# Hymba layer with differential attention, gated convolution, product-key experts and embedding gate

A Trainium2 kernel in Tile, and a series of changes to it. Each change is traced through the code, then its result is given.

The kernel runs one layer over 512 tokens: projections in split `F32R` pairs, differential attention, a 31-tap gated convolution, a product-key expert block, a gated embedding and a final norm. For the first 384 tokens the expert block is dense: `up` forms activations for each of 128 expert chunks, `gb` builds gate matrices through one-hot products, and the `c` loop accumulates six `psy` banks. The last 128 tokens gather their expert rows by indirect DMA in `sparse`. SBUF is a stack of pools on two sides, opened and released as the phases change. Tile's tracked dependencies order the engines and DMAs, and a slot is reused only after every access to its earlier tile.

## The inputs

The reference program's inputs, by name, type and shape:

~~~text
x: float32 [1, 512, 1024]
p: float32 [1, 1, 512, 256]
attn_norm_g: float32 [1, 1024]
w_in: float32 [1, 1024, 2560]
lambda_q1: float32 [1, 64]
lambda_k1: float32 [1, 64]
lambda_q2: float32 [1, 64]
lambda_k2: float32 [1, 64]
subln_g: float32 [1, 128]
conv_w: float32 [1, 31, 512]
conv_b: float32 [1, 512]
conv_ln_g: float32 [1, 512]
conv_ln_b: float32 [1, 512]
w_out: float32 [1, 1024, 1024]
ffn_norm_g: float32 [1, 1024]
peer_wq: float32 [1, 1024, 2048]
peer_keys: float32 [1, 2, 128, 128]
peer_u: float32 [1, 16384, 1024]
peer_v: float32 [1, 16384, 1024]
ple_norm_g: float32 [1, 1024]
ple_w_gate: float32 [1, 1024, 1024]
ple_w_proj: float32 [1, 256, 1024]
final_norm_g: float32 [1024]
~~~

## The kernel

This version passes the check below.

~~~python
import itertools
from contextlib import ExitStack
import numpy as np
import concourse.bass as bass
import concourse.tile as tile
from concourse import mybir
from concourse._compat import with_exitstack
F32 = mybir.dt.float32
F32R = mybir.dt.float32r
BF16 = mybir.dt.bfloat16
F16 = mybir.dt.float16
U32 = mybir.dt.uint32
I32 = mybir.dt.int32
AF = mybir.ActivationFunctionType
OP = mybir.AluOpType
AX = mybir.AxisListType
PSUM = bass.MemoryType.PSUM
S, D = 512, 1024
NT = S // 128
KT = D // 128
H, HD = 4, 64
TAPS = 31
NH, NK, TOPK = 8, 128, 16
HC = 2 * NH
NA = 3
TA = NA * 128
KEEP = 5
DIRECT = [c for c in range(8, 112) if c % 5 == 3]
GC = 8
GT = 32
NG = TA // GT
GB = 16
HG = 4
WARM = 12
MIX = 2
EMB = 8
FIRST, PER = 16, 3
ROWS = 4
ACT_EVERY = 3
GS = 16384.0
EPS = 1e-6
LAMBDA_INIT = 0.2
NEG = -3.0e38
def f32(ap):
    return ap.bitcast(F32)
@with_exitstack
def hymba_layer(ctx: ExitStack, tc: tile.TileContext, I, out):
    nc = tc.nc
    V, A, P, T = nc.vector, nc.scalar, nc.gpsimd, nc.tensor
    def load(dst, src):
        nc.sync.dma_start(dst, src)
    def split(src, hi, lo):
        A.activation(hi, src, AF.Copy)
        V.tensor_tensor(lo, src, f32(hi), op=OP.subtract)
    def mm3(ps, wh, wl, xh, xl, first, last):
        T.matmul(ps, wh, xh, start=first, stop=False)
        T.matmul(ps, wh, xl, start=False, stop=False)
        T.matmul(ps, wl, xh, start=False, stop=last)
    def rsqrt(pool, v, scale, E=V):
        shape = list(v.shape)
        a, y, w = (pool.tile(shape, F32, name="rsq%d" % i, bufs=2) for i in range(3))
        V.tensor_scalar(a, v, scale, EPS, op0=OP.mult, op1=OP.add)
        V.tensor_scalar(w.bitcast(I32), a.bitcast(I32), 1, None, op0=OP.logical_shift_right)
        V.tensor_scalar(y.bitcast(I32), w.bitcast(I32), -1.0, float(0x5F3759DF), op0=OP.mult, op1=OP.add)
        for _ in range(3):
            if shape[1] == 1:
                E.scalar_tensor_tensor(w, y, a, y, op0=OP.mult, op1=OP.mult)
            else:
                E.tensor_tensor(w, y, y, op=OP.mult)
                E.tensor_tensor(w, w, a, op=OP.mult)
            E.tensor_scalar(w, w, -0.5, 1.5, op0=OP.mult, op1=OP.add)
            E.tensor_tensor(y, y, w, op=OP.mult)
        return y
    const = ctx.enter_context(tc.tile_pool(name="const", bufs=1))
    def cload(name, shape, src, pool=None):
        t = (pool or att).tile(shape, F32, name=name)
        load(t, src)
        return t
    psf = tc.alloc_tile_pool(name="psf", bufs=6, space=PSUM)
    def bank():
        return psf.tile([128, 512], F32, name="bank")
    def bank2():
        return psf.tile([128, 512], F32, name="bank2", bufs=2)
    mid = tc.alloc_tile_pool(name="mid", bufs=1)
    cH = mid.tile([128, KT, S], F32R, name="cH")
    cL = mid.tile([128, KT, S], F32R, name="cL")
    cy = mid.tile([128, 4, S], F32, name="cy")
    att = tc.alloc_tile_pool(name="att", bufs=1, side="right")
    inp = tc.alloc_tile_pool(name="inp", bufs=1)
    ones = const.tile([128, 128], F32, name="ones")
    V.memset(ones, 1.0)
    eps = const.tile([128, 1], F32, name="eps")
    V.memset(eps, EPS)
    A.activation(att.tile([128, 1], F32, name="first"), eps, AF.Identity)
    warm = bank2()
    for _ in range(WARM):
        T.matmul(warm[:, 0:128], ones, ones, start=True, stop=True)
    g1 = cload("g1", [128, KT], I["g1"])
    xTs = []
    raw0, hi0, lo0 = (inp.tile([128, KT, 128], d, name=n, bufs=b) for d, n, b in ((F32, "wraw", 3), (F32R, "whi", 2), (F32R, "wlo", 2)))
    for k in range(KT):
        if k in (0, 2):
            load(raw0[:, 2 * k:2 * k + 4], I["w_in"][16, :, 2 * k:2 * k + 4])
        xT = inp.tile([128, S], F32, name="xT", bufs=3)
        load(xT, I["xT"][:, k])
        xTs.append(xT)
    aH = inp.tile([128, KT, S], F32R, name="aH")
    aL = inp.tile([128, KT, S], F32R, name="aL")
    for k in range(KT):
        if k in (0, 2):
            ks = slice(2 * k, 2 * k + 4)
            split(raw0[:, ks], hi0[:, ks], lo0[:, ks])
        A.activation(aH[:, k], xTs[k], AF.Identity, scale=g1[:, k:k + 1])
        V.scalar_tensor_tensor(aL[:, k], xTs[k], g1[:, k:k + 1], f32(aH[:, k]), op0=OP.mult, op1=OP.subtract)
    def weight(src, shape):
        raw = inp.tile(shape, F32, name="wraw", bufs=3)
        load(raw, src)
        hi = inp.tile(shape, F32R, name="whi", bufs=2)
        lo = inp.tile(shape, F32R, name="wlo", bufs=2)
        split(raw, hi, lo)
        return hi, lo
    def proj(i, w=None):
        hi, lo = w or weight(I["w_in"][i], [128, KT, 128])
        ps = bank()
        for k in range(KT):
            mm3(ps, hi[:, k], lo[:, k], aH[:, k], aL[:, k], k == 0, k == KT - 1)
        return ps
    PADW = TAPS - 1
    u = mid.tile([128, 4, PADW + S], F32, name="u")
    V.memset(u[:, :, 0:PADW], 0.0)
    qz = att.tile([128, H, 2, S], F32, name="qz")
    for h in range(H):
        P.memset(qz[64:128, h, 0], 0.0)
        P.memset(qz[0:64, h, 1], 0.0)
    kr = att.tile([128, H, S], F32, name="kr")
    vn = att.tile([128, NT, S], F32, name="vn")
    pgs = proj(12 + 4, (hi0, lo0))
    ident = cload("ident", [128, 128], I["ident"], const)
    iota = cload("iota", [128, 128], I["iota"].to_broadcast([128, 128]), const)
    convw = cload("convw", [128, 4, TAPS], I["convw"], mid)
    convb = cload("convb", [128, 4], I["convb"], mid)
    r1 = att.tile([128, S], F32, name="r1")
    ss = att.tile([128, NT, 2], F32, name="ss")
    for t in range(NT):
        for n in range(2):
            xt = inp.tile([128, S], F32, name="xT", bufs=3)
            load(xt, I["x"][t * 128:t * 128 + 128, n * S:n * S + S])
            A.activation(xt, xt, AF.Square, accum_out=ss[:, t, n:n + 1])
    rn = att.tile([128, NT], F32, name="rn")
    V.tensor_tensor(rn, ss[:, :, 0], ss[:, :, 1], op=OP.add)
    rn = rsqrt(att, rn, 1.0 / D)
    rp = bank2()
    for t in range(NT):
        rb = inp.tile([128, 128], F32, name="rb", bufs=2)
        A.activation(rb, ones, AF.Copy, scale=rn[:, t:t + 1])
        T.matmul(rp[:, t * 128:t * 128 + 128], rb, ident, start=True, stop=True)
    A.activation(r1, rp, AF.Copy)
    for ct in range(4):
        pg = pgs if ct == 0 else proj(12 + 4 + ct)
        sg = inp.tile([128, S], F32, name="sg", bufs=2)
        V.tensor_tensor(sg, pg, r1, op=OP.mult)
        A.activation(sg, sg, AF.Sigmoid)
        pv = proj(12 + ct)
        cvr = inp.tile([128, S], F32, name="cvr", bufs=2)
        V.tensor_tensor(cvr, pv, r1, op=OP.mult)
        V.tensor_tensor(u[:, ct, PADW:], cvr, sg, op=OP.mult)
    perm = cload("perm", [128, 128], I["perm"])
    cos = cload("cos", [128, S], I["cos"])
    sin = cload("sin", [128, S], I["sin"])
    cmask = cload("cmask", [128, 128], I["cmask"])
    clng = cload("clng", [128, 4], I["clng"], mid)
    clnb = cload("clnb", [128, 4], I["clnb"], mid)
    subg = cload("subg", [128, 1], I["subg"])
    lams = cload("lams", [128, 4, HD], I["lams"].to_broadcast([128, 4, HD]))
    maskb = att.tile([128, 128], BF16, name="maskb")
    identb = att.tile([128, 128], BF16, name="identb")
    A.activation(maskb, cmask, AF.Copy)
    A.activation(identb, ident, AF.Copy)
    V.tensor_tensor(cos, cos, r1, op=OP.mult)
    V.tensor_tensor(sin, sin, r1, op=OP.mult)
    lp = att.tile([128, 2, HD], F32, name="lp")
    lam = att.tile([128, 4], F32, name="lam")
    V.tensor_tensor(lp, lams[:, 0::2], lams[:, 1::2], op=OP.mult)
    V.tensor_reduce(lam[:, 0:2], lp, axis=AX.X, op=OP.add)
    A.activation(lam[:, 0:2], lam[:, 0:2], AF.Exp)
    V.tensor_tensor(lam[:, 2:3], lam[:, 1:2], lam[:, 0:1], op=OP.subtract)
    V.tensor_scalar(lam[:, 3:4], lam[:, 2:3], -LAMBDA_INIT, None, op0=OP.add)
    nlam = lam[:, 3:4]
    V.tensor_scalar(subg, subg, 1.0 - LAMBDA_INIT, None, op0=OP.mult)
    vps = [bank() for _ in range(NT)]
    for k2 in range(KT // 2):
        hi, lo = weight(I["w_v"][k2], [128, 2, S])
        for j in range(2):
            k = 2 * k2 + j
            for t in range(NT):
                sl = slice(t * 128, t * 128 + 128)
                mm3(vps[t], aH[:, k, sl], aL[:, k, sl], hi[:, j], lo[:, j], k == 0, k == KT - 1)
    for t in range(NT):
        A.activation(vn[:, t], vps[t], AF.Identity, scale=rn[:, t:t + 1])
    def qk(h):
        for isk in range(2):
            ps = proj(4 * isk + h)
            raw = inp.tile([128, S], F32, name="qraw", bufs=2)
            A.activation(raw, ps, AF.Copy, scale=1.0 if isk else HD ** -0.5)
            pp = bank2()
            T.matmul(pp, perm, raw, start=True, stop=True)
            rot = inp.tile([128, S], F32, name="rot", bufs=2)
            V.tensor_tensor(rot, pp, sin, op=OP.mult)
            V.tensor_tensor(raw, raw, cos, op=OP.mult)
            if isk:
                V.tensor_tensor(kr[:, h], raw, rot, op=OP.add)
            else:
                for c in range(2):
                    sl = slice(c * HD, c * HD + HD)
                    V.tensor_tensor(qz[sl, h, c], raw[sl], rot[sl], op=OP.add)
    zz = att.tile([128, H, NT, 5], F32, name="zz")
    obank, un = {}, {}
    def att_scores(h, t):
        W = (t + 1) * 128
        pr = []
        for c in range(2):
            ps = bank()
            T.matmul(ps[:, :W], qz[:, h, c, t * 128:W], kr[:, h, :W], start=True, stop=False)
            T.matmul(ps[:, t * 128:W], identb, maskb, start=False, stop=True)
            nm = att.tile([128, 1], F32, name="nm", bufs=8)
            V.tensor_reduce(nm, ps[:, :W], axis=AX.X, op=OP.max, negate=True)
            p = att.tile([128, S], F32, name="p%d" % c, bufs=MIX + 2)
            A.activation(p[:, :W], ps[:, :W], AF.Exp, bias=nm, accum_out=zz[:, h, t, c:c + 1])
            pr.append(p)
        un[h, t] = pr
    def att_mix(h, t):
        W = (t + 1) * 128
        z = zz[:, h, t]
        pr = un[h, t]
        V.reciprocal(z[:, 2:4], z[:, 0:2])
        V.tensor_scalar(z[:, 4:5], z[:, 3:4], z[:, 0:1], nlam, op0=OP.mult, op1=OP.mult)
        V.scalar_tensor_tensor(pr[0][:, :W], pr[1][:, :W], z[:, 4:5], pr[0][:, :W], op0=OP.mult, op1=OP.add)
        tp = bank()
        for kb in range(t + 1):
            T.transpose(tp[:, kb * 128:kb * 128 + 128], pr[0][:, kb * 128:kb * 128 + 128], ident)
        aT = att.tile([128, S], F32, name="aT", bufs=2)
        A.activation(aT[:, :W], tp[:, :W], AF.Copy)
        un[h, t] = aT
    def att_value(h, t):
        if t == 0:
            obank[h] = bank2()
        aT = un.pop((h, t))
        for kb in range(t + 1):
            T.matmul(obank[h][:, t * 128:t * 128 + 128], aT[:, kb * 128:kb * 128 + 128],
                     vn[:, kb, h * 128:h * 128 + 128], start=kb == 0, stop=kb == t)
        if t == NT - 1:
            sub_norm(h)
    ob = {}
    def sub_norm(h):
        osb = att.tile([128, NT, 128], F32, name="osb", bufs=2)
        of = att.tile([128, NT], F32, name="of", bufs=2)
        for t in range(NT):
            A.activation(osb[:, t], obank[h][:, t * 128:t * 128 + 128], AF.Square, scale=zz[:, h, t, 2:3], accum_out=of[:, t:t + 1])
        if h < H - 1:
            of = rsqrt(att, of, 1.0 / 128, P)
        else:
            A.activation(of, of, AF.Sqrt, bias=eps, scale=1.0 / 128)
            V.reciprocal(of, of)
        V.tensor_tensor(of, of, zz[:, h, :, 2], op=OP.mult)
        for t in range(NT):
            A.activation(osb[:, t], obank[h][:, t * 128:t * 128 + 128], AF.Copy, scale=of[:, t:t + 1])
        ob[h] = osb
    def head_out(h):
        tp = bank()
        for t in range(NT):
            T.transpose(tp[:, t * 128:t * 128 + 128], ob[h][:, t], ident)
        A.activation(cH[:, h], tp, AF.Identity, scale=subg)
        V.scalar_tensor_tensor(cL[:, h], tp, subg, f32(cH[:, h]), op0=OP.mult, op1=OP.subtract)
    emb = []
    def embed_load():
        pv, wv = (I[i].rearrange("(k p) n -> p k n", p=128) for i in ("pT", "wp"))
        for src in (pv, wv[:, :, 0:512], wv[:, :, 512:]):
            emb.append(inp.tile([128, KT, 128], F32, name="wraw", bufs=3).rearrange("p (k a) c -> p k (a c)", k=2))
            load(emb[-1], src)
    ed = tc.dram_tile([NT, 128, D], F32, name="e_spill")
    def embed(t, n):
        ps = bank()
        for k in range(2):
            T.matmul(ps, emb[0][:, k, t * 128:t * 128 + 128], emb[1 + n][:, k], start=k == 0, stop=k == 1)
        es = inp.tile([128, S], F32, name="cvr", bufs=2)
        A.activation(es, ps, AF.Copy)
        load(ed[t, :, n * 512:n * 512 + 512], es)
    units = [(h, t) for h in range(H) for t in range(NT)]
    qk(0)
    qk(1)
    for i in range(len(units) + MIX + 1):
        if i < len(units):
            h, t = units[i]
            att_scores(h, t)
            if t == NT - 1 and h + 2 < H:
                qk(h + 2)
        if 0 <= i - MIX < len(units):
            att_mix(*units[i - MIX])
        if 0 <= i - MIX - 1:
            h, t = units[i - MIX - 1]
            att_value(h, t)
            if t == 2 and h > 0:
                head_out(h - 1)
        if i == EMB:
            embed_load()
        if 0 <= i - EMB - 1 < 2 * NT:
            embed(*divmod(i - EMB - 1, 2))
    head_out(H - 1)
    inp.release()
    att.release()
    wop = tc.alloc_tile_pool(name="wop", bufs=1, reuse_waits="tile")
    woH, woL = [], []
    for k in range(KT):
        raw = wop.tile([128, D], F32, name="woraw", bufs=2)
        load(raw, I["w_out"][k * 128:(k + 1) * 128])
        woH.append(wop.tile([128, D], F32R, name="woH%d" % k))
        woL.append(wop.tile([128, D], F32R, name="woL%d" % k))
        split(raw, woH[k], woL[k])
    for ct in range(4):
        A.activation(cy[:, ct], u[:, ct, 0:S], AF.Identity, scale=convw[:, ct, 0:1], bias=convb[:, ct:ct + 1])
        for j in range(1, TAPS):
            V.scalar_tensor_tensor(cy[:, ct], u[:, ct, j:j + S], convw[:, ct, j:j + 1], cy[:, ct], op0=OP.mult, op1=OP.add)
    mean = bank2()
    for ct in range(4):
        T.matmul(mean, ones, cy[:, ct], start=ct == 0, stop=ct == 3)
    mu = wop.tile([128, S], F32, name="mu")
    A.activation(mu, mean, AF.Copy, scale=1.0 / 512)
    var = bank2()
    for ct in range(4):
        V.tensor_tensor(cy[:, ct], cy[:, ct], mu, op=OP.subtract)
        sq = wop.tile([128, S], F32, name="csq", bufs=2)
        A.activation(sq, cy[:, ct], AF.Square)
        T.matmul(var, ones, sq, start=ct == 0, stop=ct == 3)
    A.activation(mu, var, AF.Sqrt, bias=eps, scale=1.0 / 512)
    V.reciprocal(mu, mu)
    for ct in range(4):
        V.tensor_tensor(cy[:, ct], cy[:, ct], mu, op=OP.mult)
        A.activation(cy[:, ct], cy[:, ct], AF.Silu, scale=clng[:, ct:ct + 1], bias=clnb[:, ct:ct + 1])
        split(cy[:, ct], cH[:, H + ct], cL[:, H + ct])
    hd = tc.dram_tile([NT, 128, D], F32, name="h1_spill")
    ad = tc.dram_tile([NK - KEEP - len(DIRECT), 128, TA], F32, name="a_spill")
    gd = tc.dram_tile([NG, 128, NK, GT], F32, name="g_spill")
    mB = const.tile([128, D], F32, name="mB")
    bidx = const.tile([128, NH * TOPK], U32, name="bidx")
    bgate = const.tile([128, NH * TOPK], F32, name="bgate")
    mhl = tc.alloc_tile_pool(name="mhl", bufs=1, side="right", reuse_waits="tile")
    mTH = mhl.tile([128, KT, S], F32R, name="mTH")
    mTL = mhl.tile([128, KT, S], F32R, name="mTL")
    op = tc.alloc_tile_pool(name="op", bufs=2, reuse_waits="tile")
    fg = op.tile([128, D], F32, name="fg", bufs=1)
    load(fg, I["fg"].to_broadcast([128, D]))
    pss = {}
    def outp(t, n, k0, k1):
        if k0 == 0:
            pss[t, n] = bank()
        sl = slice(t * 128, t * 128 + 128)
        ns = slice(n * 512, n * 512 + 512)
        for k in range(k0, k1):
            mm3(pss[t, n], cH[:, k, sl], cL[:, k, sl], woH[k][:, ns], woL[k][:, ns], k == 0, k == KT - 1)
    ms = {}
    def norm2(t):
        sl = slice(t * 128, t * 128 + 128)
        xt = op.tile([128, D], F32, name="xt")
        load(xt, I["x"][sl])
        h1 = op.tile([128, D], F32, name="h1")
        for n in range(2):
            ns = slice(n * 512, n * 512 + 512)
            V.tensor_tensor(h1[:, ns], pss[t, n], xt[:, ns], op=OP.add)
        load(hd[t], h1)
        rs = op.tile([128, 2], F32, name="rs")
        for n in range(2):
            ns = slice(n * 512, n * 512 + 512)
            A.activation(xt[:, ns], h1[:, ns], AF.Square, accum_out=rs[:, n:n + 1])
        V.tensor_tensor(rs[:, 0:1], rs[:, 0:1], rs[:, 1:2], op=OP.add)
        inv = rsqrt(op, rs[:, 0:1], 1.0 / D)
        ms[t] = mB if t == NA else op.tile([128, D], F32, name="m")
        for n in range(2):
            ns = slice(n * 512, n * 512 + 512)
            V.scalar_tensor_tensor(ms[t][:, ns], h1[:, ns], inv, fg[:, ns], op0=OP.mult, op1=OP.mult)
    def turn(t):
        sl = slice(t * 128, t * 128 + 128)
        for g in range(2):
            tp = bank2()
            for j in range(4):
                k = 4 * g + j
                T.transpose(tp[:, j * 128:j * 128 + 128], ms[t][:, k * 128:k * 128 + 128], ident)
            tv = tp.rearrange("p (k t) -> p k t", k=4)
            ks = slice(4 * g, 4 * g + 4)
            A.activation(mTH[:, ks, sl], tv, AF.Copy)
            V.tensor_tensor(mTL[:, ks, sl], tv, f32(mTH[:, ks, sl]), op=OP.subtract)
    for k0, k1 in ((0, H - 1), (H - 1, H)):
        for t in range(NA):
            for n in range(2):
                outp(t, n, k0, k1)
    for t in range(NA):
        for n in range(2):
            outp(t, n, H, KT)
        norm2(t)
    for n in range(2):
        outp(NA, n, 0, KT)
    norm2(NA)
    for t in range(NA):
        turn(t)
    turn(NA)
    op.release()
    wop.release()
    mid.release()
    psf.release()
    psu = ctx.enter_context(tc.tile_pool(name="psu", bufs=2, space=PSUM, reuse_waits="tile"))
    psr = tc.alloc_tile_pool(name="psr", bufs=6, space=PSUM, reuse_waits="tile")
    def rbank():
        return psr.tile([128, 512], F32, name="rbank")
    gap = tc.alloc_tile_pool(name="gap", bufs=KEEP, reuse_waits="tile")
    gp = tc.alloc_tile_pool(name="gp", bufs=1, reuse_waits="tile")
    ba = gp.tile([128, NH * TOPK], F32, name="ba")
    bh = gp.tile([128, NH * TOPK], F32, name="bh")
    acc = gp.tile([128, D], F32, name="acc")
    rbp = tc.alloc_tile_pool(name="rbp", bufs=1, side="right", reuse_waits="tile")
    urp = tc.alloc_tile_pool(name="urp", bufs=2, side="right", reuse_waits="tile")
    rt = tc.alloc_tile_pool(name="rt", bufs=1, reuse_waits="tile")
    wqp = tc.alloc_tile_pool(name="wqp", bufs=2, reuse_waits="tile")
    keysT = wqp.tile([128, 2, NK], F32, name="keysT", bufs=1)
    load(keysT, I["keysT"])
    def store(pool, n):
        return (pool.tile([128, n, NH, 2, TOPK], F32, name="sv"), pool.tile([128, n, NH, 2, TOPK], U32, name="si"),
                pool.tile([128, n, NH, TOPK], F32, name="cs"), pool.tile([128, n, NH, TOPK], U32, name="ci"))
    setA, setB = store(rt, NA), store(rbp, 1)
    jrep = rbp.tile([128, TOPK, 128], F16, name="jrep")
    A.activation(jrep, iota[:, 0:TOPK, None].to_broadcast([128, TOPK, 128]), AF.Copy)
    ne1 = rt.tile([128, NA, 128], F32, name="ne1")
    e1T = rt.tile([128, NA, 128], F16, name="e1T")
    e2T = rt.tile([128, NA, 128], F16, name="e2T")
    gTH = rt.tile([128, NA, 128], F16, name="gTH")
    gTL = rt.tile([128, NA, 128], F16, name="gTL")
    irep = rt.tile([128, 128, 2], F16, name="irep")
    A.activation(irep, iota[:, :, None].to_broadcast([128, 128, 2]), AF.Copy)
    def top16(src, vals, idx, n):
        scr = rbp.tile([128, 128], F32, name="tscr", bufs=2)
        V.max(vals[:, 0:8], src)
        V.max_index(idx[:, 0:8], vals[:, 0:8], src)
        V.match_replace(scr[:, :n], vals[:, 0:8], src, NEG)
        V.max(vals[:, 8:16], scr[:, :n])
        V.max_index(idx[:, 8:16], vals[:, 8:16], scr[:, :n])
    NC0, NCAND = 4 * TOPK, 4 * TOPK + 12 * 4
    def pairs(st, t, h):
        sv, si, cs, ci = st
        hs = slice(h, h + HG)
        cand = rbp.tile([128, HG, NCAND], F32, name="cand")
        V.tensor_tensor(cand[:, :, 0:NC0].rearrange("p h (a b) -> p h a b", a=4), sv[:, t, hs, 0, 0:4][:, :, :, None].to_broadcast([128, HG, 4, TOPK]),
                        sv[:, t, hs, 1][:, :, None, :].to_broadcast([128, HG, 4, TOPK]), op=OP.add)
        V.tensor_tensor(cand[:, :, NC0:].rearrange("p h (a b) -> p h b a", a=12), sv[:, t, hs, 0, 4:TOPK][:, :, None, :].to_broadcast([128, HG, 4, 12]),
                        sv[:, t, hs, 1, 0:4][:, :, :, None].to_broadcast([128, HG, 4, 12]), op=OP.add)
        for j in range(HG):
            top16(cand[:, j], cs[:, t, h + j], ci[:, t, h + j], NCAND)
    def decode(st, t):
        sv, si, cs, ci = st
        ef = rbp.tile([128, 3, NH * TOPK], F32, name="ef")
        s16 = rbp.tile([128, 2, TOPK, NH], F16, name="s16")
        V.tensor_copy(s16, si[:, t].rearrange("p h c j -> p c j h"))
        late, fa, fb = (rbp.tile([128, TOPK, NH], F32, name="dc%d" % i) for i in range(3))
        iu = rbp.tile([128, NH, TOPK], U32, name="iu")
        iv = iu.rearrange("p h k -> p k h")
        V.tensor_scalar(late, ci[:, t].rearrange("p h k -> p k h"), float(NC0), None, op0=OP.is_ge)
        for c in range(2):
            if c == 0:
                V.tensor_scalar(iu, ci[:, t], 4, None, op0=OP.logical_shift_right)
                V.tensor_copy(fa, iv)
                V.tensor_scalar(iu, ci[:, t], 2, None, op0=OP.logical_shift_right)
                V.scalar_tensor_tensor(fb, iv, -12.0, fa, op0=OP.add, op1=OP.subtract)
            else:
                V.tensor_scalar(iu, ci[:, t], 15, None, op0=OP.bitwise_and)
                V.tensor_copy(fa, iv)
                V.tensor_scalar(iu, ci[:, t], 3, None, op0=OP.bitwise_and)
                V.tensor_tensor(fb, iv, fa, op=OP.subtract)
            V.tensor_tensor(fb, fb, late, op=OP.mult)
            fi = rbp.tile([128, TOPK, NH], F16, name="fi")
            V.tensor_tensor(fi, fa, fb, op=OP.add)
            eq = rbp.tile([128, TOPK, TOPK, NH], F16, name="eq")
            ev = eq.rearrange("p j k h -> p j (k h)")
            V.tensor_tensor(ev, jrep, fi.rearrange("p k h -> p (k h)")[:, None, :].to_broadcast([128, TOPK, 128]), op=OP.is_equal)
            V.tensor_tensor(eq, eq, s16[:, c][:, :, None, :].to_broadcast([128, TOPK, TOPK, NH]), op=OP.mult)
            for n in (8, 4, 2):
                V.tensor_tensor(ev[:, 0:n], ev[:, 0:n], ev[:, n:2 * n], op=OP.add)
            V.tensor_tensor(ef[:, c], ev[:, 0], ev[:, 1], op=OP.add)
        gt = rbp.tile([128, NH, TOPK], F32, name="gts")
        V.tensor_tensor(gt, cs[:, t], cs[:, t, :, 0:1].to_broadcast([128, NH, TOPK]), op=OP.subtract)
        A.activation(gt, gt, AF.Exp)
        gs = rbp.tile([128, NH], F32, name="gs")
        V.tensor_reduce(gs, gt, axis=AX.X, op=OP.add)
        V.reciprocal(gs, gs)
        V.tensor_tensor(ef[:, 2].rearrange("p (k h) -> p h k", h=NH), gt, gs[:, :, None].to_broadcast([128, NH, TOPK]), op=OP.mult)
        return ef
    def decodeA(t):
        ef = decode(setA, t)
        tp = rbank()
        for c in range(3):
            T.transpose(tp[:, c * 128:c * 128 + 128], ef[:, c], ident)
        A.activation(ne1[:, t], tp[:, 0:128], AF.Copy, scale=-1.0)
        A.activation(e1T[:, t], tp[:, 0:128], AF.Copy)
        A.activation(e2T[:, t], tp[:, 128:256], AF.Copy)
        A.activation(gTH[:, t], tp[:, 256:384], AF.Copy, scale=GS)
        V.scalar_tensor_tensor(gTL[:, t], tp[:, 256:384], GS, gTH[:, t], op0=OP.mult, op1=OP.subtract)
    def routeB():
        ef = decode(setB, 0)
        V.tensor_copy(bgate, ef[:, 2])
        V.scalar_tensor_tensor(bidx, ef[:, 0], float(NK), ef[:, 1], op0=OP.mult, op1=OP.add)
    def new_row():
        return gp.tile([128, D], F32, name="row", bufs=4)
    def sparse(i):
        j = i % 128
        row = new_row()
        P.indirect_dma_start(out=row, out_offset=None, in_=I["u"] if i < 128 else I["v"],
                             in_offset=bass.IndirectOffsetOnAxis(ap=bidx[:, j:j + 1], axis=0))
        if i < 128:
            scr = gp.tile([128, D], F32, name="scr")
            tc.keep_in_program_order(V.scalar_tensor_tensor(scr, row, 1.0, mB, op0=OP.mult, op1=OP.mult, accum_out=ba[:, j:j + 1]))
            if j % 32 == 31:
                js = slice(j - 31, j + 1)
                A.activation(bh[:, js], ba[:, js], AF.Gelu)
                V.tensor_tensor(bh[:, js], bh[:, js], bgate[:, js], op=OP.mult)
        elif j == 0:
            V.tensor_scalar(acc, row, bh[:, 0:1], None, op0=OP.mult)
        else:
            tc.keep_in_program_order(V.scalar_tensor_tensor(acc, row, bh[:, j:j + 1], acc, op0=OP.mult, op1=OP.add))
    ga = {}
    spilled = {c: i for i, c in enumerate(c for c in range(KEEP, NK) if c not in DIRECT)}
    first = list(range(KEEP)) + list(spilled)
    EARLY = len(first)
    def up(c):
        raw = urp.tile([128, KT, 128], F32, name="uraw", bufs=4)
        load(raw, I["ut"][c])
        hi = urp.tile([128, KT, 128], F32R, name="uhi", bufs=3)
        lo = urp.tile([128, KT, 128], F32R, name="ulo", bufs=3)
        A.activation(hi, raw, AF.Copy)
        (P if c in first[:FIRST] else V).tensor_tensor(lo, raw, f32(hi), op=OP.subtract)
        ps = psu.tile([128, 512], F32, name="ups")
        for k in range(KT):
            mm3(ps[:, :TA], hi[:, k], lo[:, k], mTH[:, k, :TA], mTL[:, k, :TA], k == 0, k == KT - 1)
        if c in spilled:
            av = urp.tile([128, TA], F32, name="av")
            A.activation(av, ps[:, :TA], AF.Gelu)
            load(ad[spilled[c]], av)
        else:
            ga[c] = gap.tile([128, TA], F32, name="ga")
            A.activation(ga[c], ps[:, :TA], AF.Gelu)
    for h in range(NH):
        for c in range(2):
            raw = wqp.tile([128, KT, 128], F32, name="qraw", bufs=3)
            load(raw, I["wq"][2 * h + c])
            hi = wqp.tile([128, KT, 128], F32R, name="qhi")
            lo = wqp.tile([128, KT, 128], F32R, name="qlo")
            A.activation(hi, raw, AF.Copy)
            P.tensor_tensor(lo, raw, f32(hi), op=OP.subtract)
            ps = rbank()
            for k in range(KT):
                mm3(ps, hi[:, k], lo[:, k], mTH[:, k], mTL[:, k], k == 0, k == KT - 1)
            qT = wqp.tile([128, S], F32, name="qT")
            A.activation(qT, ps, AF.Copy)
            sp = rbank()
            for t in range(NT):
                T.matmul(sp[:, t * 128:t * 128 + 128], qT[:, t * 128:t * 128 + 128], keysT[:, c], start=True, stop=True)
            top16(sp[:, NA * 128:], setB[0][:, 0, h, c], setB[1][:, 0, h, c], 128)
            for t in range(NA):
                top16(sp[:, t * 128:t * 128 + 128], setA[0][:, t, h, c], setA[1][:, t, h, c], 128)
        if h % HG == HG - 1:
            pairs(setB, 0, h + 1 - HG)
    wqp.release()
    gst = tc.alloc_tile_pool(name="gst", bufs=2, reuse_waits="tile")
    nu, nxt = 0, 0
    def more(n):
        nonlocal nu
        while n > 0 and nu < EARLY:
            up(first[nu])
            nu += 1
            n -= 1
    def rows(n):
        nonlocal nxt
        while n > 0 and nxt < 128:
            sparse(nxt)
            nxt += 1
            n -= 1
    routeB()
    more(FIRST)
    for t in range(NA):
        for h in range(0, NH, HG):
            pairs(setA, t, h)
            rows(2)
        decodeA(t)
        rows(2)
        more(4)
        for b in range(128 // GT):
            stage = gst.tile([128, NK, GT], F32, name="stage")
            for g in range(GT // GB):
                tk = b * GT + g * GB
                more(PER)
                rows(ROWS)
                sh = [128, GB // 2, 128, 2]
                def pairwise(v):
                    return v[:, t, tk:tk + GB].rearrange("p (g i) -> p g i", i=2)[:, :, None, :].to_broadcast(sh)
                it = irep[:, None].to_broadcast(sh)
                if (tk // GB + t * (128 // GB)) % ACT_EVERY == ACT_EVERY - 1:
                    o1 = gst.tile([128, GB, 128], F16, name="o1", bufs=2)
                    for j in range(GB):
                        A.activation(o1[:, j], iota, AF.Abs, bias=ne1[:, t, tk + j:tk + j + 1])
                    A.activation(o1, o1, AF.Relu, bias=ones[:, 0:1], scale=-1.0)
                    pick1 = [o1[:, j] for j in range(GB)]
                else:
                    o1 = gst.tile(sh, F16, name="o1", bufs=2)
                    V.tensor_tensor(o1, it, pairwise(e1T), op=OP.is_equal)
                    pick1 = [o1[:, j // 2, :, j % 2] for j in range(GB)]
                eq = gst.tile(sh, F16, name="eq2", bufs=1)
                o2 = gst.tile([128, 2] + sh[1:], F16, name="o2")
                V.tensor_tensor(eq, it, pairwise(e2T), op=OP.is_equal)
                V.tensor_tensor(o2[:, 0], eq, pairwise(gTH), op=OP.mult)
                V.tensor_tensor(o2[:, 1], eq, pairwise(gTL), op=OP.mult)
                for q in range(GB // 4):
                    gb = rbank()
                    for j in range(4):
                        jj = 4 * q + j
                        for i in range(2):
                            T.matmul(gb[:, j * 128:j * 128 + 128], o2[:, i, jj // 2, :, jj % 2], pick1[jj], start=i == 0, stop=i == 1)
                    t0 = g * GB + 4 * q
                    A.activation(stage[:, :, t0:t0 + 4].rearrange("p e t -> p t e"),
                                 gb.rearrange("p (t e) -> p t e", t=4), AF.Copy, scale=1.0 / GS)
            load(gd[t * (128 // GT) + b], stage)
    gst.release()
    rt.release()
    psr.release()
    psy = tc.alloc_tile_pool(name="psy", bufs=1, space=PSUM, reuse_waits="tile")
    ex = tc.alloc_tile_pool(name="ex", bufs=2, reuse_waits="tile")
    xr = tc.alloc_tile_pool(name="xr", bufs=2, reuse_waits="tile")
    y = [[psy.tile([128, 512], F32, name="y%d%d" % (t, n)) for n in range(2)] for t in range(NA)]
    gt = {}
    def down_prep(c):
        if c % GC == 0:
            gt[c // GC] = xr.tile([128, NG, GC, GT], F32, name="gt")
            load(gt[c // GC], gd[:, :, c:c + GC, :].rearrange("g p c t -> p g c t"))
        raw = xr.tile([128, D], F32, name="vraw", bufs=3)
        load(raw, I["v"][c * 128:c * 128 + 128])
        hi = ex.tile([128, D], F32R, name="vhi")
        lo = ex.tile([128, D], F32R, name="vlo")
        split(raw, hi, lo)
        hf = xr.tile([128, TA], F32, name="hf")
        hH = ex.tile([128, TA], F32R, name="hH")
        hL = ex.tile([128, TA], F32R, name="hL")
        V.tensor_tensor(hf.rearrange("p (g t) -> p g t", g=NG), ga.pop(c).rearrange("p (g t) -> p g t", g=NG), gt[c // GC][:, :, c % GC], op=OP.mult)
        split(hf, hH, hL)
        return hi, lo, hH, hL
    def down(c, t, hi, lo, hH, hL):
        sl = slice(t * 128, t * 128 + 128)
        for w, x, l in ((hH, hi, False), (hH, lo, False), (hL, hi, True)):
            for n in range(2):
                T.matmul(y[t][n], w[:, sl], x[:, n * 512:n * 512 + 512], start=c == 0 and w is hH and x is hi,
                         stop=c == NK - 1 and l)
    def ple(t, h2, pool, pbank):
        n_ = pool.tile([128, D], F32, name="n", bufs=1)
        rs = gp.tile([128, 4], F32, name="rs2", bufs=2)
        A.activation(n_, h2, AF.Square, accum_out=rs[:, 0:1])
        V.scalar_tensor_tensor(n_, h2, rsqrt(gp, rs[:, 0:1], 1.0 / D), pg, op0=OP.mult, op1=OP.mult)
        yield
        nH, nL = (pool.tile([128, KT, 128], F32R, name=i) for i in ("nH", "nL"))
        for g in range(2):
            tp = pbank()
            for j in range(4):
                k = 4 * g + j
                T.transpose(tp[:, j * 128:j * 128 + 128], n_[:, k * 128:k * 128 + 128], ident)
            split(tp.rearrange("p (k t) -> p k t", k=4), nH[:, 4 * g:4 * g + 4], nL[:, 4 * g:4 * g + 4])
        et = pool.tile([128, D], F32, name="et", bufs=1)
        load(et, ed[t])
        yield
        end = t == NA - 1
        cuts = (0, 512, 768, 1024) if end else (0, 512, 1024)
        for n in range(len(cuts) - 1):
            ns = slice(cuts[n], cuts[n + 1])
            gps = pbank()[:, 0:cuts[n + 1] - cuts[n]]
            for k in range(KT):
                mm3(gps, nH[:, k], nL[:, k], wgH[:, k, ns], wgL[:, k, ns], k == 0, k == KT - 1)
            sg = pool.tile([128, 512], F32, name="sg", bufs=1)[:, 0:cuts[n + 1] - cuts[n]]
            A.activation(sg, gps, AF.Sigmoid)
            V.tensor_tensor(sg, sg, et[:, ns], op=OP.mult)
            V.tensor_tensor(h2[:, ns], h2[:, ns], sg, op=OP.add)
            A.activation(et[:, ns], h2[:, ns], AF.Square, accum_out=rs[:, 1 + n:2 + n])
            if end:
                V.tensor_tensor(n_[:, ns], h2[:, ns], fin[:, ns], op=OP.mult)
            if n > 0:
                V.tensor_tensor(rs[:, 1 + n:2 + n], rs[:, 1 + n:2 + n], rs[:, n:n + 1], op=OP.add)
            yield
        inv = rsqrt(gp, rs[:, n + 1:n + 2], 1.0 / D)
        if end:
            V.tensor_scalar(h2[:, 0:512], n_[:, 0:512], inv, None, op0=OP.mult)
            A.activation(h2[:, 512:], n_[:, 512:], AF.Copy, scale=inv)
        for n in range(2):
            ns = slice(n * 512, n * 512 + 512)
            if not end:
                V.scalar_tensor_tensor(h2[:, ns], h2[:, ns], inv, fin[:, ns], op0=OP.mult, op1=OP.mult)
            load(out[t * 128:t * 128 + 128, ns], h2[:, ns])
        yield
    more(EARLY)
    NU = NK - 24
    nxt0 = nxt
    def weight(c):
        return c + 1 + sum(n <= c + KEEP for n in DIRECT)
    def sched(c):
        return nxt0 + (256 - nxt0) * weight(c) / weight(NU + 10)
    def ups():
        return psu.tile([128, 512], F32, name="ups")
    h2 = [None] * NT
    for c in range(NK):
        if KEEP + c in DIRECT:
            up(KEEP + c)
        elif KEEP + c < NK:
            ga[KEEP + c] = gap.tile([128, TA], F32, name="ga")
            load(ga[KEEP + c], ad[spilled[KEEP + c]])
        parts = down_prep(c)
        if c < NK - 2:
            for t in range(NA):
                down(c, t, *parts)
        elif c == NK - 2:
            last = parts
        while nxt < 256 and nxt < sched(c):
            sparse(nxt)
            nxt += 1
        if c == NU - 1:
            urp.release()
            rbp.release()
            mhl.release()
            tw = tc.alloc_tile_pool(name="tw", bufs=1, side="right", reuse_waits="tile")
            wgH = tw.tile([128, KT, D], F32R, name="wgH")
            wgL = tw.tile([128, KT, D], F32R, name="wgL")
            pg = tw.tile([128, D], F32, name="pg")
            load(pg, I["pg"].to_broadcast([128, D]))
            fin = tw.tile([128, D], F32, name="fin")
            load(fin, I["fin"].to_broadcast([128, D]))
        if NU <= c < NU + 2 * KT and (c - NU) % 2 == 0:
            k = (c - NU) // 2
            raw = tw.tile([128, D], F32, name="et")
            load(raw, I["wg"][k * 128:(k + 1) * 128])
            split(raw, wgH[:, k], wgL[:, k])
        if c == NU + 12:
            assert nxt == 256
            h1 = new_row()
            load(h1, hd[NA])
            V.tensor_tensor(acc, acc, h1, op=OP.add)
            gB = ple(NA, acc, tw, ups)
            next(gB)
            for t in range(NA):
                h2[t] = new_row()
                load(h2[t], hd[t])
        if c == NU + 14:
            next(gB)
    xr.release()
    tl = tc.alloc_tile_pool(name="tl", bufs=2, reuse_waits="tile")
    gens = []
    banks = itertools.cycle((t, n) for t in range(NA) for n in range(2))
    def tbank():
        return psy.tile([128, 512], F32, name="y%d%d" % next(banks))
    for t in range(NA):
        down(NK - 2, t, *last)
        down(NK - 1, t, *parts)
        for n in range(2):
            ns = slice(n * 512, n * 512 + 512)
            V.tensor_tensor(h2[t][:, ns], h2[t][:, ns], y[t][n], op=OP.add)
        gens.append(ple(t, h2[t], tl, tbank))
    next(gens[0])
    for g in gB:
        pass
    for i in range(11):
        for t in range(NA):
            if i >= 2 * t:
                next(gens[t], None)
    tl.release()
    ex.release()
    gp.release()
    psy.release()
    gap.release()
    tw.release()
def _arrays(a):
    c = np.ascontiguousarray
    w = a["w_in"][0].reshape(KT, 128, 2560)
    t = {
        "x": c(a["x"][0]),
        "xT": c(a["x"][0].T.reshape(KT, 128, S).transpose(1, 0, 2)),
        "w_in": c(w.reshape(KT, 128, 20, 128).transpose(2, 1, 0, 3)),
        "w_v": c(w[:, :, 1024:1536].reshape(KT // 2, 2, 128, S).transpose(0, 2, 1, 3)),
        "g1": c(a["attn_norm_g"][0].reshape(KT, 128).T),
        "lams": c(np.stack([a["lambda_q1"][0], a["lambda_k1"][0], a["lambda_q2"][0], a["lambda_k2"][0]])[None]),
        "subg": c(a["subln_g"][0][:, None]),
        "convw": c(a["conv_w"][0].T.reshape(4, 128, TAPS).transpose(1, 0, 2)),
        "convb": c(a["conv_b"][0].reshape(4, 128).T),
        "clng": c(a["conv_ln_g"][0].reshape(4, 128).T),
        "clnb": c(a["conv_ln_b"][0].reshape(4, 128).T),
        "w_out": c(a["w_out"][0]),
        "fg": c(a["ffn_norm_g"]),
        "wq": c(a["peer_wq"][0].reshape(KT, 128, HC, 128).transpose(2, 1, 0, 3)),
        "keysT": c(a["peer_keys"][0].transpose(2, 0, 1)),
        "u": c(a["peer_u"][0]),
        "ut": c(a["peer_u"][0].reshape(NK, 128, KT, 128).transpose(0, 3, 2, 1)),
        "v": c(a["peer_v"][0]),
        "pg": c(a["ple_norm_g"]),
        "wg": c(a["ple_w_gate"][0]),
        "wp": c(a["ple_w_proj"][0]),
        "pT": c(a["p"][0, 0].T),
        "fin": c(a["final_norm_g"][None]),
    }
    f = np.float32
    inv = (f(1.0) / f(10000.0) ** (np.arange(32, dtype=f) * f(2.0) / f(HD))).astype(f)
    ang = np.arange(S, dtype=f)[:, None] * inv[None]
    cs, sn = np.cos(ang).T.astype(f), np.sin(ang).T.astype(f)
    t["cos"] = c(np.concatenate([cs] * 4))
    t["sin"] = c(np.concatenate([-sn, sn] * 2))
    i = np.arange(128)
    t["perm"] = (i[:, None] == (i[None] ^ 32)).astype(f)
    t["ident"] = np.eye(128, dtype=f)
    t["iota"] = i[None].astype(f)
    t["cmask"] = np.where(i[None] <= i[:, None], f(0), f(NEG)).astype(f)
    return t
def kernel(**inputs):
    import concourse.bacc as bacc
    from concourse.bass_utils import run_bass_kernel_spmd
    nc = bacc.Bacc("TRN2", target_bir_lowering=False, num_devices=1)
    arrays = _arrays({k: np.asarray(v) for k, v in inputs.items()})
    I = {k: nc.dram_tensor("in_%s" % k, v.shape, F32, kind="ExternalInput").ap() for k, v in arrays.items()}
    out = nc.dram_tensor("out_0_dram", (S, D), F32, kind="ExternalOutput").ap()
    with tile.TileContext(nc) as tc:
        hymba_layer(tc, I, out)
    r = run_bass_kernel_spmd(nc, [{"in_%s" % k: v for k, v in arrays.items()}], core_ids=[0])
    return r.results[0]["out_0_dram"].reshape(1, S, D)
~~~

## The check

Each version is built for the chip and then run in the instruction-level simulator with its race detector on. The run must end, and the outputs must be finite and agree with the reference within bounds. A version can fail by a data race (a PSUM bank conflict among them), a semaphore race, a deadlock, NaN or inf, wrong values, a read of memory that it has not written, or a refusal by the build. The simulator fills memory that was never written with NaN and refuses most reads of bytes that still belong to an earlier tile. Tile gives a tile its slot at its first write; tiles of one tag take their slots in the order in which the code first writes them, while other ready work may be reordered; a deadlock over slots is found when the kernel is built.

## Change 1, to the kernel above

~~~diff
--- before.py
+++ after.py
@@ -24,7 +24,7 @@
 HC = 2 * NH
 NA = 3
 TA = NA * 128
-KEEP = 5
+KEEP = 6
 DIRECT = [c for c in range(8, 112) if c % 5 == 3]
 GC = 8
 GT = 32
@@ -414,7 +414,6 @@
     gp = tc.alloc_tile_pool(name="gp", bufs=1, reuse_waits="tile")
     ba = gp.tile([128, NH * TOPK], F32, name="ba")
     bh = gp.tile([128, NH * TOPK], F32, name="bh")
-    acc = gp.tile([128, D], F32, name="acc")
     rbp = tc.alloc_tile_pool(name="rbp", bufs=1, side="right", reuse_waits="tile")
     urp = tc.alloc_tile_pool(name="urp", bufs=2, side="right", reuse_waits="tile")
     rt = tc.alloc_tile_pool(name="rt", bufs=1, reuse_waits="tile")
@@ -512,8 +511,7 @@
         P.indirect_dma_start(out=row, out_offset=None, in_=I["u"] if i < 128 else I["v"],
                              in_offset=bass.IndirectOffsetOnAxis(ap=bidx[:, j:j + 1], axis=0))
         if i < 128:
-            scr = gp.tile([128, D], F32, name="scr")
-            tc.keep_in_program_order(V.scalar_tensor_tensor(scr, row, 1.0, mB, op0=OP.mult, op1=OP.mult, accum_out=ba[:, j:j + 1]))
+            tc.keep_in_program_order(V.scalar_tensor_tensor(row, row, 1.0, mB, op0=OP.mult, op1=OP.mult, accum_out=ba[:, j:j + 1]))
             if j % 32 == 31:
                 js = slice(j - 31, j + 1)
                 A.activation(bh[:, js], ba[:, js], AF.Gelu)
@@ -526,8 +524,9 @@
     spilled = {c: i for i, c in enumerate(c for c in range(KEEP, NK) if c not in DIRECT)}
     first = list(range(KEEP)) + list(spilled)
     EARLY = len(first)
+    third = first[2:EARLY - 8:3]
     def up(c):
-        raw = urp.tile([128, KT, 128], F32, name="uraw", bufs=4)
+        raw = urp.tile([128, KT, 128], F32, name="uraw", bufs=5)
         load(raw, I["ut"][c])
         hi = urp.tile([128, KT, 128], F32R, name="uhi", bufs=3)
         lo = urp.tile([128, KT, 128], F32R, name="ulo", bufs=3)
@@ -537,7 +536,7 @@
         for k in range(KT):
             mm3(ps[:, :TA], hi[:, k], lo[:, k], mTH[:, k, :TA], mTL[:, k, :TA], k == 0, k == KT - 1)
         if c in spilled:
-            av = urp.tile([128, TA], F32, name="av")
+            av = urp.tile([128, TA], F32, name="av", bufs=3)
             A.activation(av, ps[:, :TA], AF.Gelu)
             load(ad[spilled[c]], av)
         else:
@@ -630,6 +629,7 @@
     ex = tc.alloc_tile_pool(name="ex", bufs=2, reuse_waits="tile")
     xr = tc.alloc_tile_pool(name="xr", bufs=2, reuse_waits="tile")
     y = [[psy.tile([128, 512], F32, name="y%d%d" % (t, n)) for n in range(2)] for t in range(NA)]
+    acc = ex.tile([128, D], F32, name="acc", bufs=1)
     gt = {}
     def down_prep(c):
         if c % GC == 0:
~~~

The change raises `KEEP` to six, moves `acc` from `gp` to `ex`, writes the product in `sparse` over `row` instead of `scr`, deepens `uraw` and `av`, and defines an unused list `third`. Two things are to be checked: whether the pools open beside `gst` fit in SBUF together, and whether every use of `acc` falls between the opening and the release of `ex`.

`wqp.release()` stands directly before `gst`, so seven other SBUF pools are open. Per partition `const` takes 6.53125 KiB, `mhl` 32, `rbp` 18.53125 and `rt` 14. `gap` holds six 1.5 KiB tiles, 9. `gp` without `acc` and `scr` takes 17.25. `urp` holds five `uraw`, three `uhi` and three `ulo` of 4 KiB and three `av` of 1.5 KiB, 48.5. These make 145.8125, and `gst` adds 60: 205.8125. The Trainium skill's SBUF page leaves 208 KiB after the descriptor scratch, so they fit.

`sparse` touches `acc` only from `i` equal to 128. Each of three token groups issues 38 rows, so `nxt` is 114 when `ex` opens, and the write under `j == 0` comes inside the `c` loop. The last user is `gB`, which `for g in gB:` exhausts before `ex.release()`.

The product written over `row` matches it element for element, only `accum_out` is read afterwards, and the next gather into that slot waits for this instruction. When `ex` and `xr` open, `rt` and `gst` are gone, and the total is 131.8125 plus 26 plus 39, 196.8125 KiB. In the `c` loop the refill `ga[KEEP + c]` takes the slot that the product in `down_prep(c)` frees, and that product does not need the refill. Every use is covered.

Verdict: it passes the check.

Result: the version passed the check.

## Change 2, on top of change 1

This one passes the check and is taken as given; later changes start from it.

~~~diff
--- before.py
+++ after.py
@@ -35,7 +35,7 @@
 MIX = 2
 EMB = 8
 FIRST, PER = 16, 3
-ROWS = 4
+ROWS, POOLED = 4, 4
 ACT_EVERY = 3
 GS = 16384.0
 EPS = 1e-6
@@ -366,13 +366,15 @@
         for n in range(2):
             ns = slice(n * 512, n * 512 + 512)
             V.tensor_tensor(h1[:, ns], pss[t, n], xt[:, ns], op=OP.add)
-        load(hd[t], h1)
+        nc.scalar.dma_start(hd[t], h1)
         rs = op.tile([128, 2], F32, name="rs")
         for n in range(2):
             ns = slice(n * 512, n * 512 + 512)
             A.activation(xt[:, ns], h1[:, ns], AF.Square, accum_out=rs[:, n:n + 1])
         V.tensor_tensor(rs[:, 0:1], rs[:, 0:1], rs[:, 1:2], op=OP.add)
-        inv = rsqrt(op, rs[:, 0:1], 1.0 / D)
+        inv = op.tile([128, 1], F32, name="inv")
+        A.activation(inv, rs[:, 0:1], AF.Sqrt, bias=eps, scale=1.0 / D)
+        V.reciprocal(inv, inv)
         ms[t] = mB if t == NA else op.tile([128, D], F32, name="m")
         for n in range(2):
             ns = slice(n * 512, n * 512 + 512)
@@ -531,17 +533,36 @@
         hi = urp.tile([128, KT, 128], F32R, name="uhi", bufs=3)
         lo = urp.tile([128, KT, 128], F32R, name="ulo", bufs=3)
         A.activation(hi, raw, AF.Copy)
-        (P if c in first[:FIRST] else V).tensor_tensor(lo, raw, f32(hi), op=OP.subtract)
-        ps = psu.tile([128, 512], F32, name="ups")
+        (P if c in first[:POOLED] else V).tensor_tensor(lo, raw, f32(hi), op=OP.subtract)
+        ps = rbank() if c in third else psu.tile([128, 512], F32, name="ups")
         for k in range(KT):
             mm3(ps[:, :TA], hi[:, k], lo[:, k], mTH[:, k, :TA], mTL[:, k, :TA], k == 0, k == KT - 1)
         if c in spilled:
-            av = urp.tile([128, TA], F32, name="av", bufs=3)
+            av = urp.tile([128, TA], F32, name="av")
             A.activation(av, ps[:, :TA], AF.Gelu)
             load(ad[spilled[c]], av)
         else:
             ga[c] = gap.tile([128, TA], F32, name="ga")
             A.activation(ga[c], ps[:, :TA], AF.Gelu)
+    def keys(h, c, ps):
+        qT = wqp.tile([128, S], F32, name="qT")
+        A.activation(qT, ps, AF.Copy)
+        sp = rbank()
+        for t in range(NT):
+            T.matmul(sp[:, t * 128:t * 128 + 128], qT[:, t * 128:t * 128 + 128], keysT[:, c], start=True, stop=True)
+        top16(sp[:, NA * 128:], setB[0][:, 0, h, c], setB[1][:, 0, h, c], 128)
+        for t in range(NA):
+            top16(sp[:, t * 128:t * 128 + 128], setA[0][:, t, h, c], setA[1][:, t, h, c], 128)
+        if c and h % HG == HG - 1:
+            pairs(setB, 0, h + 1 - HG)
+    nu = 0
+    def more(n):
+        nonlocal nu
+        while n > 0 and nu < EARLY:
+            up(first[nu])
+            nu += 1
+            n -= 1
+    scored = None
     for h in range(NH):
         for c in range(2):
             raw = wqp.tile([128, KT, 128], F32, name="qraw", bufs=3)
@@ -553,25 +574,13 @@
             ps = rbank()
             for k in range(KT):
                 mm3(ps, hi[:, k], lo[:, k], mTH[:, k], mTL[:, k], k == 0, k == KT - 1)
-            qT = wqp.tile([128, S], F32, name="qT")
-            A.activation(qT, ps, AF.Copy)
-            sp = rbank()
-            for t in range(NT):
-                T.matmul(sp[:, t * 128:t * 128 + 128], qT[:, t * 128:t * 128 + 128], keysT[:, c], start=True, stop=True)
-            top16(sp[:, NA * 128:], setB[0][:, 0, h, c], setB[1][:, 0, h, c], 128)
-            for t in range(NA):
-                top16(sp[:, t * 128:t * 128 + 128], setA[0][:, t, h, c], setA[1][:, t, h, c], 128)
-        if h % HG == HG - 1:
-            pairs(setB, 0, h + 1 - HG)
+            if scored:
+                keys(*scored)
+            scored = h, c, ps
+    keys(*scored)
     wqp.release()
     gst = tc.alloc_tile_pool(name="gst", bufs=2, reuse_waits="tile")
-    nu, nxt = 0, 0
-    def more(n):
-        nonlocal nu
-        while n > 0 and nu < EARLY:
-            up(first[nu])
-            nu += 1
-            n -= 1
+    nxt = 0
     def rows(n):
         nonlocal nxt
         while n > 0 and nxt < 128:
~~~

## Change 3, on top of change 2

~~~diff
--- before.py
+++ after.py
@@ -35,7 +35,7 @@
 MIX = 2
 EMB = 8
 FIRST, PER = 16, 3
-ROWS, POOLED = 4, 4
+ROWS = 4
 ACT_EVERY = 3
 GS = 16384.0
 EPS = 1e-6
@@ -366,15 +366,13 @@
         for n in range(2):
             ns = slice(n * 512, n * 512 + 512)
             V.tensor_tensor(h1[:, ns], pss[t, n], xt[:, ns], op=OP.add)
-        nc.scalar.dma_start(hd[t], h1)
+        load(hd[t], h1)
         rs = op.tile([128, 2], F32, name="rs")
         for n in range(2):
             ns = slice(n * 512, n * 512 + 512)
             A.activation(xt[:, ns], h1[:, ns], AF.Square, accum_out=rs[:, n:n + 1])
         V.tensor_tensor(rs[:, 0:1], rs[:, 0:1], rs[:, 1:2], op=OP.add)
-        inv = op.tile([128, 1], F32, name="inv")
-        A.activation(inv, rs[:, 0:1], AF.Sqrt, bias=eps, scale=1.0 / D)
-        V.reciprocal(inv, inv)
+        inv = rsqrt(op, rs[:, 0:1], 1.0 / D)
         ms[t] = mB if t == NA else op.tile([128, D], F32, name="m")
         for n in range(2):
             ns = slice(n * 512, n * 512 + 512)
@@ -533,12 +531,12 @@
         hi = urp.tile([128, KT, 128], F32R, name="uhi", bufs=3)
         lo = urp.tile([128, KT, 128], F32R, name="ulo", bufs=3)
         A.activation(hi, raw, AF.Copy)
-        (P if c in first[:POOLED] else V).tensor_tensor(lo, raw, f32(hi), op=OP.subtract)
-        ps = rbank() if c in third else psu.tile([128, 512], F32, name="ups")
+        (P if c in first[:FIRST] else V).tensor_tensor(lo, raw, f32(hi), op=OP.subtract)
+        ps = psu.tile([128, 512], F32, name="ups")
         for k in range(KT):
             mm3(ps[:, :TA], hi[:, k], lo[:, k], mTH[:, k, :TA], mTL[:, k, :TA], k == 0, k == KT - 1)
         if c in spilled:
-            av = urp.tile([128, TA], F32, name="av")
+            av = urp.tile([128, TA], F32, name="av", bufs=3)
             A.activation(av, ps[:, :TA], AF.Gelu)
             load(ad[spilled[c]], av)
         else:
@@ -555,13 +553,6 @@
             top16(sp[:, t * 128:t * 128 + 128], setA[0][:, t, h, c], setA[1][:, t, h, c], 128)
         if c and h % HG == HG - 1:
             pairs(setB, 0, h + 1 - HG)
-    nu = 0
-    def more(n):
-        nonlocal nu
-        while n > 0 and nu < EARLY:
-            up(first[nu])
-            nu += 1
-            n -= 1
     scored = None
     for h in range(NH):
         for c in range(2):
@@ -580,7 +571,13 @@
     keys(*scored)
     wqp.release()
     gst = tc.alloc_tile_pool(name="gst", bufs=2, reuse_waits="tile")
-    nxt = 0
+    nu, nxt = 0, 0
+    def more(n):
+        nonlocal nu
+        while n > 0 and nu < EARLY:
+            up(first[nu])
+            nu += 1
+            n -= 1
     def rows(n):
         nonlocal nxt
         while n > 0 and nxt < 128:
~~~

The change restores `rsqrt` and the sync-queue store in `norm2`, gpsimd subtraction for `FIRST` chunks and `psu` banks for all of `up`, gives `av` three buffers, and moves `more` below `keys`. Two things are to be checked: whether `urp` with five `uraw` and three `av` buffers fits beside `gst`, and whether the delayed `keys` reads each `ps` before its `rbank` slot is reused.

With three `av` buffers `urp` takes five `uraw` at 4 KiB, three `uhi`, three `ulo` and 4.5 KiB, 48.5 KiB per partition. Beside it `const` holds 6.53125, `mhl` 32, `rbp` 18.53125, `rt` 14, `gap` six tiles or 9, and `gp` 17.25, since `acc` lives in `ex` and the product overwrites `row`. The sum is 145.8125. `gst` needs 60, and 205.8125 is below the 208 KiB usable, so the pool is placed.

The projection of each `(h, c)` takes an `rbank`, and its copy to `qT` is printed in the next trip after one further projection, or after the loop for the last. Apart from the two ends, the requests alternate between projection and scores over six slots. Each copy needs only its own matmuls and a `qT` slot, which is freed by the score matmuls two heads-and-halves earlier. The scores are read by `top16` in the same `keys` call. No reader stands after the request that waits for its slot, and the release of `ps` includes that copy. `more` is first called after `routeB()`, so its new place changes no issue order.

Verdict: it passes the check.

Result: the version passed the check.

## Change 4, on top of change 2

~~~diff
--- before.py
+++ after.py
@@ -35,7 +35,7 @@
 MIX = 2
 EMB = 8
 FIRST, PER = 16, 3
-ROWS, POOLED = 4, 4
+ROWS = 4
 ACT_EVERY = 3
 GS = 16384.0
 EPS = 1e-6
@@ -366,15 +366,13 @@
         for n in range(2):
             ns = slice(n * 512, n * 512 + 512)
             V.tensor_tensor(h1[:, ns], pss[t, n], xt[:, ns], op=OP.add)
-        nc.scalar.dma_start(hd[t], h1)
+        load(hd[t], h1)
         rs = op.tile([128, 2], F32, name="rs")
         for n in range(2):
             ns = slice(n * 512, n * 512 + 512)
             A.activation(xt[:, ns], h1[:, ns], AF.Square, accum_out=rs[:, n:n + 1])
         V.tensor_tensor(rs[:, 0:1], rs[:, 0:1], rs[:, 1:2], op=OP.add)
-        inv = op.tile([128, 1], F32, name="inv")
-        A.activation(inv, rs[:, 0:1], AF.Sqrt, bias=eps, scale=1.0 / D)
-        V.reciprocal(inv, inv)
+        inv = rsqrt(op, rs[:, 0:1], 1.0 / D)
         ms[t] = mB if t == NA else op.tile([128, D], F32, name="m")
         for n in range(2):
             ns = slice(n * 512, n * 512 + 512)
@@ -533,12 +531,12 @@
         hi = urp.tile([128, KT, 128], F32R, name="uhi", bufs=3)
         lo = urp.tile([128, KT, 128], F32R, name="ulo", bufs=3)
         A.activation(hi, raw, AF.Copy)
-        (P if c in first[:POOLED] else V).tensor_tensor(lo, raw, f32(hi), op=OP.subtract)
+        (P if c in first[:FIRST] else V).tensor_tensor(lo, raw, f32(hi), op=OP.subtract)
         ps = rbank() if c in third else psu.tile([128, 512], F32, name="ups")
         for k in range(KT):
             mm3(ps[:, :TA], hi[:, k], lo[:, k], mTH[:, k, :TA], mTL[:, k, :TA], k == 0, k == KT - 1)
         if c in spilled:
-            av = urp.tile([128, TA], F32, name="av")
+            av = urp.tile([128, TA], F32, name="av", bufs=3)
             A.activation(av, ps[:, :TA], AF.Gelu)
             load(ad[spilled[c]], av)
         else:
@@ -555,13 +553,6 @@
             top16(sp[:, t * 128:t * 128 + 128], setA[0][:, t, h, c], setA[1][:, t, h, c], 128)
         if c and h % HG == HG - 1:
             pairs(setB, 0, h + 1 - HG)
-    nu = 0
-    def more(n):
-        nonlocal nu
-        while n > 0 and nu < EARLY:
-            up(first[nu])
-            nu += 1
-            n -= 1
     scored = None
     for h in range(NH):
         for c in range(2):
@@ -580,7 +571,13 @@
     keys(*scored)
     wqp.release()
     gst = tc.alloc_tile_pool(name="gst", bufs=2, reuse_waits="tile")
-    nxt = 0
+    nu, nxt = 0, 0
+    def more(n):
+        nonlocal nu
+        while n > 0 and nu < EARLY:
+            up(first[nu])
+            nu += 1
+            n -= 1
     def rows(n):
         nonlocal nxt
         while n > 0 and nxt < 128:
~~~

The change restores `rsqrt` and the sync-queue store in `norm2` and gpsimd subtraction for `FIRST` chunks, gives `av` three buffers, moves `more` below `keys`, and keeps `rbank` for `third`. Two things are to be checked: whether the `rbank` slots shared by `up`, `decodeA` and `gb` can always be freed in code order, and whether `urp` with three `av` buffers fits beside `gst`.

The `rbank` tag has six slots. Each `third` chunk takes one, fills it with 24 matmuls and empties it by the `AF.Gelu` in the same `up` call. `decodeA` takes one for three transposes and reads it in the five lines that follow. Each `gb` gets eight matmuls and is copied to `stage` before the next request. The Gelu of a spilled chunk needs an `av` slot, freed by a store three spilled chunks back, that of a kept chunk has a free `ga` slot, and `stage` needs the store two blocks back. Every reader and everything it waits on is printed before the next `rbank` request, so no circle forms. The chunks issued before `psr.release()` number 16 plus three times 28, 100, and the last `third` index is 98.

`urp` holds 20 KiB of `uraw`, 12 of `uhi`, 12 of `ulo` and 4.5 of `av`, 48.5. With `const` 6.53125, `mhl` 32, `rbp` 18.53125, `rt` 14, `gap` 9 and `gp` 17.25 the sum is 145.8125. Adding 60 for `gst` gives 205.8125, under the 208 KiB usable per partition.

Verdict: it passes the check.

Result: the version passed the check.

## Change 5, on top of change 2

~~~diff
--- before.py
+++ after.py
@@ -416,6 +416,7 @@
     gp = tc.alloc_tile_pool(name="gp", bufs=1, reuse_waits="tile")
     ba = gp.tile([128, NH * TOPK], F32, name="ba")
     bh = gp.tile([128, NH * TOPK], F32, name="bh")
+    acc = gp.tile([128, D], F32, name="acc")
     rbp = tc.alloc_tile_pool(name="rbp", bufs=1, side="right", reuse_waits="tile")
     urp = tc.alloc_tile_pool(name="urp", bufs=2, side="right", reuse_waits="tile")
     rt = tc.alloc_tile_pool(name="rt", bufs=1, reuse_waits="tile")
@@ -538,7 +539,7 @@
         for k in range(KT):
             mm3(ps[:, :TA], hi[:, k], lo[:, k], mTH[:, k, :TA], mTL[:, k, :TA], k == 0, k == KT - 1)
         if c in spilled:
-            av = urp.tile([128, TA], F32, name="av")
+            av = urp.tile([128, TA], F32, name="av", bufs=3)
             A.activation(av, ps[:, :TA], AF.Gelu)
             load(ad[spilled[c]], av)
         else:
~~~

The change adds an `acc` tile in `gp`, whose name is later rebound to the tile in `ex`, and gives `av` three buffers. Two things are to be checked: whether `gp` and `urp` with these tiles fit in SBUF beside `gst` and the other open pools, and whether `sparse` and `ple` use only the `acc` allocated in `ex`.

`gp` holds `ba` and `bh`, 1 KiB together, four `row` of 4 KiB and 0.25 KiB of small tiles, and now the tag `acc` of 4 KiB: 21.25 KiB. A pool reserves its buffers for each tag asked of it. A slot is handed out at the first write, but the space belongs to the pool whether or not that write comes. `urp` holds five `uraw`, three `uhi`, three `ulo` and three `av`, 48.5. With `const` 6.53125, `mhl` 32, `rbp` 18.53125, `rt` 14 and `gap` 9 the sum is 149.8125.

`gst` needs two `stage`, two `o1`, one `eq2` and two `o2`, 60 KiB. The total of 209.8125 exceeds the 208 KiB that the Trainium skill's SBUF page leaves per partition, so `gst` has no room.

The name itself is harmless. `rows` stops at 128 and only 114 rows are issued before `acc = ex.tile(...)`, while `sparse` uses `acc` only from `i` of 128 and `ple` gets it later. All uses reach the tile in `ex`, and the first tile is never written, yet it costs its 4 KiB.

Verdict: the build refuses it.

Result: the version was refused by the build.

~~~text
ValueError: Not enough space for pool "gst" with 60 kb per partition, max_allocated=0 in MemoryType.SB. There was 58.03125 kb per partition left
  Pool allocated at kernel.py:583
  line 835, in kernel: hymba_layer(tc, I, out)
~~~

## Change 6, on top of change 2

~~~diff
--- before.py
+++ after.py
@@ -35,7 +35,7 @@
 MIX = 2
 EMB = 8
 FIRST, PER = 16, 3
-ROWS, POOLED = 4, 4
+ROWS = 4
 ACT_EVERY = 3
 GS = 16384.0
 EPS = 1e-6
@@ -366,15 +366,13 @@
         for n in range(2):
             ns = slice(n * 512, n * 512 + 512)
             V.tensor_tensor(h1[:, ns], pss[t, n], xt[:, ns], op=OP.add)
-        nc.scalar.dma_start(hd[t], h1)
+        load(hd[t], h1)
         rs = op.tile([128, 2], F32, name="rs")
         for n in range(2):
             ns = slice(n * 512, n * 512 + 512)
             A.activation(xt[:, ns], h1[:, ns], AF.Square, accum_out=rs[:, n:n + 1])
         V.tensor_tensor(rs[:, 0:1], rs[:, 0:1], rs[:, 1:2], op=OP.add)
-        inv = op.tile([128, 1], F32, name="inv")
-        A.activation(inv, rs[:, 0:1], AF.Sqrt, bias=eps, scale=1.0 / D)
-        V.reciprocal(inv, inv)
+        inv = rsqrt(op, rs[:, 0:1], 1.0 / D)
         ms[t] = mB if t == NA else op.tile([128, D], F32, name="m")
         for n in range(2):
             ns = slice(n * 512, n * 512 + 512)
@@ -533,7 +531,7 @@
         hi = urp.tile([128, KT, 128], F32R, name="uhi", bufs=3)
         lo = urp.tile([128, KT, 128], F32R, name="ulo", bufs=3)
         A.activation(hi, raw, AF.Copy)
-        (P if c in first[:POOLED] else V).tensor_tensor(lo, raw, f32(hi), op=OP.subtract)
+        (P if c in first[:FIRST] else V).tensor_tensor(lo, raw, f32(hi), op=OP.subtract)
         ps = rbank() if c in third else psu.tile([128, 512], F32, name="ups")
         for k in range(KT):
             mm3(ps[:, :TA], hi[:, k], lo[:, k], mTH[:, k, :TA], mTL[:, k, :TA], k == 0, k == KT - 1)
@@ -555,13 +553,6 @@
             top16(sp[:, t * 128:t * 128 + 128], setA[0][:, t, h, c], setA[1][:, t, h, c], 128)
         if c and h % HG == HG - 1:
             pairs(setB, 0, h + 1 - HG)
-    nu = 0
-    def more(n):
-        nonlocal nu
-        while n > 0 and nu < EARLY:
-            up(first[nu])
-            nu += 1
-            n -= 1
     scored = None
     for h in range(NH):
         for c in range(2):
@@ -580,7 +571,13 @@
     keys(*scored)
     wqp.release()
     gst = tc.alloc_tile_pool(name="gst", bufs=2, reuse_waits="tile")
-    nxt = 0
+    nu, nxt = 0, 0
+    def more(n):
+        nonlocal nu
+        while n > 0 and nu < EARLY:
+            up(first[nu])
+            nu += 1
+            n -= 1
     def rows(n):
         nonlocal nxt
         while n > 0 and nxt < 128:
~~~

The change restores `rsqrt` and the sync-queue store in `norm2` and gpsimd subtraction for `FIRST` chunks, moves `more` below `keys`, and keeps two `av` buffers and `rbank` for `third`. Two things are to be checked: whether the `rbank` slots shared by `up`, `decodeA` and `gb` can always be freed in code order, and whether the last `third` chunk is issued before `psr.release()`.

Three kinds of caller share the six `rbank` slots once `keys` has finished: 33 `third` chunks, three `decodeA` calls and 96 `gb` tiles. Each fills its bank and prints the readers of that bank before another bank is requested: one `AF.Gelu`, the four copies and one subtraction of `decodeA`, or one copy to `stage`. The Gelu of a spilled chunk writes an `av` slot, and with two slots it waits for the store of the spilled chunk two back; that of a kept chunk has a free `ga` slot. `stage` waits for the store two blocks back. All of these stand earlier in the code than the request that waits, so slots free in order.

The chunks issued under `psr` are 16 from `more(FIRST)` and three times 4 plus 24, 100 in all. `third` ends at index 98, so its last bank is taken before `psr.release()`. The seven later chunks use `psu`.

The gpsimd subtraction reads `raw` and `hi` and writes `lo`, all in SBUF. `urp` takes 47 KiB, the open pools 144.3125, and with 60 for `gst` the total is 204.3125 of 208.

Verdict: it passes the check.

Result: the version passed the check.
